# A change to a kernel

A Trainium2 kernel in Tile for eight cores. Each change is traced through the code before it is run; then its result is given, and at the end why.

## The inputs

From the reference program:

~~~python
D_MODEL = 1024
BATCH = 1
SEQ = 1024
DEPTH = 1
FOX_HEADS = 8
FOX_HEAD_DIM = 64
FOX_WIDTH = FOX_HEADS * FOX_HEAD_DIM
Q_BLOCK = 128
GLA_HEADS = 4
GLA_KEY_DIM = 64
GLA_VAL_DIM = 128
GLA_K_WIDTH = GLA_HEADS * GLA_KEY_DIM
GLA_V_WIDTH = GLA_HEADS * GLA_VAL_DIM
GLA_GATE_RANK = 16
GLA_TAU = 16.0
GLA_CHUNK = 64
POOL_WINDOWS = (2, 4, 8, 16)
POOL_GROUPS = len(POOL_WINDOWS)
POOL_GROUP_DIM = 128
POOL_WIDTH = POOL_GROUPS * POOL_GROUP_DIM
N_BRANCHES = 3
RMS_EPS = 1e-6
IN_SPLITS = (FOX_WIDTH, FOX_WIDTH, FOX_WIDTH, FOX_HEADS,
             GLA_K_WIDTH, GLA_K_WIDTH, GLA_V_WIDTH, GLA_GATE_RANK,
             POOL_WIDTH,
             FOX_WIDTH, GLA_V_WIDTH, POOL_WIDTH,
             N_BRANCHES * D_MODEL)
IN_WIDTH = sum(IN_SPLITS)
kernel_name = 'hybrid_fox_gla_pool_gated_block'
_drawn_inputs = setup_float32
def setup_float32(seed: int = 0) -> dict:
    key = jax.random.key(0)
    ks = jax.random.split(key, 18)
    f32 = jnp.float32
    def nrm(k, shape, std):
        return jax.random.normal(k, shape, f32) * std
    return {
        'x': nrm(ks[0], (BATCH, SEQ, D_MODEL), 1.0),
        'c': nrm(ks[1], (BATCH, D_MODEL), 1.0),
        'w_ada': nrm(ks[2], (DEPTH, D_MODEL, 3 * D_MODEL), 0.5 * D_MODEL ** -0.5),
        'b_ada': nrm(ks[3], (DEPTH, 3 * D_MODEL), 0.01),
        'g_pre': 1.0 + nrm(ks[4], (DEPTH, D_MODEL), 0.1),
        'g_post': 1.0 + nrm(ks[5], (DEPTH, D_MODEL), 0.1),
        'w_in': nrm(ks[6], (DEPTH, D_MODEL, IN_WIDTH), D_MODEL ** -0.5),
        'b_forget': 2.0 + nrm(ks[7], (DEPTH, FOX_HEADS), 0.5),
        'w_gla_gate': nrm(ks[8], (DEPTH, GLA_GATE_RANK, GLA_K_WIDTH), GLA_GATE_RANK ** -0.5),
        'b_gla_gate': nrm(ks[9], (DEPTH, GLA_K_WIDTH), 0.1),
        'g_gla_norm': 1.0 + nrm(ks[10], (DEPTH, GLA_V_WIDTH), 0.1),
        'w_pool': nrm(ks[11], (DEPTH, POOL_GROUPS, POOL_GROUP_DIM, POOL_GROUP_DIM), POOL_GROUP_DIM ** -0.5),
        'pool_scale': 1.0 + nrm(ks[12], (DEPTH, POOL_WIDTH), 0.1),
        'w_br_fox': nrm(ks[13], (DEPTH, FOX_WIDTH, D_MODEL), FOX_WIDTH ** -0.5),
        'w_br_gla': nrm(ks[14], (DEPTH, GLA_V_WIDTH, D_MODEL), GLA_V_WIDTH ** -0.5),
        'w_br_pool': nrm(ks[15], (DEPTH, POOL_WIDTH, D_MODEL), POOL_WIDTH ** -0.5),
        'w_out': nrm(ks[16], (DEPTH, D_MODEL, D_MODEL), D_MODEL ** -0.5),
    }
def setup_float32(seed=0):
    import zlib
    import numpy as np
    out = dict(_drawn_inputs(seed))
    spreads = {}
    factors = {'b_ada': 4.411, 'b_gla_gate': 5.77, 'g_gla_norm': 2.82, 'pool_scale': 3.156}
    for name, (base, spread) in spreads.items():
        noise = np.random.default_rng([zlib.crc32(name.encode()), seed]).standard_normal(out[name].shape)
        drawn = base * np.exp(spread * noise) if base else spread * noise
        out[name] = jnp.asarray(drawn.astype(out[name].dtype))
    for name, factor in factors.items():
        out[name] = (out[name] * factor).astype(out[name].dtype)
    return out
def setup_inputs():
    return {k: jnp.asarray(v).astype(jnp.bfloat16) for k, v in setup_float32(0).items()}
~~~

## The kernel

This version passes the check below. Parts that the changes do not touch are left out, as marked.

~~~python
import numpy as np
import ml_dtypes
from contextlib import ExitStack
import concourse.bass as bass
from concourse import mybir
BF = mybir.dt.bfloat16
F32 = mybir.dt.float32
ACTF = mybir.ActivationFunctionType
ALU = mybir.AluOpType
AX = mybir.AxisListType
GROUPS = [list(range(8))]
HEAD = ("core_a", "core_b")
# ... lines 13 to 17 left out
O_M = 4632
# ... lines 19 to 29 left out
def _consts():
    idx = np.arange(128)
    ident = np.eye(128, dtype=np.float32)
    mask_s = np.where(idx[None, :] > idx[:, None], -1e30, 0.0)
    mask_t = mask_s.T
    tri = (idx[:, None] <= idx[None, :]).astype(np.float32)
    ones = np.ones((128, 128), np.float32)
    sel = np.zeros((128, 3, 128), np.float32)
    for k, r in enumerate((5, 6, 7)):
        sel[r, k, :] = 1.0
    cb = np.concatenate([ident, mask_s, mask_t, tri, ones, sel.reshape(128, 384)], axis=1)
    cf = np.concatenate([tri, ones, ident[:, :8]], axis=1)
    bands = np.zeros((4, 128, 2, 144), np.float32)
    for g, w in enumerate((2, 4, 8, 16)):
        tp = idx[:, None]
        t = np.arange(144)[None, :]
        win = ((t - w < tp) & (tp <= t)).astype(np.float32)
        eye = (tp == t).astype(np.float32)
        bands[g, :, 0] = win / np.minimum(t + 1, w) - eye
        bands[g, :, 1] = win / w - eye
    b16 = ml_dtypes.bfloat16
    return cb.astype(b16), cf.astype(np.float32), bands.reshape(4 * 128, 288).astype(b16)
def kernel(tc, ins, outs):
    nc = tc.nc
    out = outs[0]
    x, w_in = ins["x"], ins["w_in"]
    cb_np, cf_np, band_np = _consts()
    cb_d = nc.inline_tensor(cb_np, name="cb_const")
    cf_d = nc.inline_tensor(cf_np, name="cf_const")
    band_d = nc.inline_tensor(band_np, name="band_const")
    pid = nc.partition_id()
    head = pid // 2
    half = pid % 2
    with (
        tc.sbuf_pool(name="const", bufs=1) as cp,
        tc.psum_pool(name="pbig", bufs=3) as pbig,
        tc.psum_pool(name="psm", bufs=2) as psm,
        ExitStack() as st,
    ):
        def big():
            return pbig.tile([128, 1024], F32, name="big")
        def small():
            return psm.tile([128, 512], F32, name="small")
        c_col = cp.tile([128, 8], BF, name="c_col")
        bada = cp.tile([128, 3], BF, name="bada")
        cb = cp.tile([128, 8 * 128], BF, name="cb")
        ident = cp.tile([128, 128], BF, name="ident")
        cf = cp.tile([128, 264], F32, name="cf")
        band = cp.tile([128, 2, 144], BF, name="band")
        gpre = cp.tile([128, 8], BF, name="gpre")
        bfor = cp.tile([128, 1], BF, name="bfor")
        bgla = cp.tile([128, 1], BF, name="bgla")
        ggla = cp.tile([128, 1], BF, name="ggla")
        pscale = cp.tile([64, 1], BF, name="pscale")
        wgate = cp.tile([128, 128], BF, name="wgate")
        wpool = cp.tile([128, 64], BF, name="wpool")
        ident = ident[:]
        mask_s = cb[:, 128:256]
        mask_t = cb[:, 256:384]
        tri = cb[:, 384:512]
        ones = cb[:, 512:640]
        CT = 464
        CN = 321
        wh = cp.tile([128, 8, CT], BF, name="wh")
        wn = cp.tile([128, 8, CN], BF, name="wn")
        hT = cp.tile([128, 8, 1024], BF, name="hT")
        hT_own = cp.tile([128, 8, 128], BF, name="hT_own")
        nat = cp.tile([128, 8, 384], BF, name="nat")
        wbr = cp.tile([128, 3, 4, 1024], BF, name="wbr")
        oga = [cp.tile([128, 4, 128], BF, name=f"oga{b}") for b in range(3)]
        macc = cp.tile([128, 8, 128], BF, name="macc")
        wmp = st.enter_context(tc.sbuf_pool(name="wmp", bufs=3, reuse_waits="tile"))
        wp = st.enter_context(tc.sbuf_pool(name="work", bufs=1, reuse_waits="tile"))
        def f4(name):
            return wp.tile([128, 1024], F32, name=name, tag="f4", bufs=4)
        def tmp(name):
            return wp.tile([128, 1024], BF, name=name, tag="tmp", bufs=3)
        def big16(name):
            return wmp.tile([128, 8, 1024], BF, name=name, tag="big16")
        xs = big16("xs")
        wada = wp.tile([128, 8, 384], BF, name="wada", tag="ada")
        nc.scalar.preload_act_table_set("natural_log_exp_and_others")
        nc.scalar.dma_start(out=c_col[:], in_=ins["c"][0, :].rearrange("(k p) -> p k", p=128), allow_slow_non_contiguous=True)
# ... lines 113 to 127 stand in the diff
        wcols(wn[:, :, 256:320], O_FV + pid * 64, 64)
# ... lines 129 to 134 stand in the diff
        nc.sync.dma_start(out=wgate[64:80, 64:128], in_=ins["w_gla_gate"][0])
        nc.sync.dma_start(out=bfor[:], in_=ins["b_forget"][:, :].to_broadcast([128, 1]))
        wcols(wh[:, :, 208:272], O_FQ + pid * 64, 64)
        wcols(wh[:, :, 272:336], O_FK + pid * 64, 64)
        nc.sync.dma_start(out=cf[:], in_=cf_d[:])
        wcols(wh[:, :, 336:400], O_ZF + pid * 64, 64)
        wcols(wh[:, :, 400:464], O_ZG + pid * 64, 64)
        nc.sync.dma_start(out=cb[:], in_=cb_d[:])
        wcols(wh[:, :, 0:64], O_GQ + head * 64, 64)
        wcols(wh[:, :, 64:128], O_GK + head * 64, 64)
        nc.sync.dma_start(out=band[:], in_=band_d[bass.ds(head * 128, 128), :].rearrange("p (a b) -> p a b", a=2))
        nc.sync.dma_start(out=wpool[:], in_=ins["w_pool"][0, 0])
        nc.sync.dma_start(out=ggla[64:128, :], in_=ins["g_gla_norm"][0, :].unsqueeze(1))
        nc.sync.dma_start(out=pscale[:], in_=ins["pool_scale"][0, :].unsqueeze(1))
        wms = {}
        def load_wm(b):
            wms[b] = big16("wm")
            c0 = O_M + (2, 1, 0)[b] * 1024
            for k in range(0, 8, 4):
                nc.sync.dma_start(out=wms[b][:, k:k + 4, :], in_=w_in[0, k * 128:(k + 4) * 128, c0:c0 + 1024].rearrange("(k p) c -> p k c", p=128))
        def load_wbr(b):
            nc.sync.dma_start(out=wbr[:, b], in_=ins[("w_br_pool", "w_br_gla", "w_br_fox")[b]][0].rearrange("(p j) d -> p j d", j=4))
        for b in range(3):
            load_wm(b)
        for b in range(3):
            load_wbr(b)
        gpost = wp.tile([128, 1024], BF, name="gpost")
        x_own = wp.tile([128, 1024], BF, name="x_own")
        nc.sync.dma_start(out=gpost[:], in_=ins["g_post"][:, :].to_broadcast([128, 1024]))
        nc.sync.dma_start(out=x_own[:], in_=x[0, bass.ds(pid * 128, 128), :])
        e_c = cp.tile([128, 8], F32, name="e_c")
        r_c = cp.tile([128, 8], F32, name="r_c")
        sc = cp.tile([128, 8], BF, name="sc")
        mcol = cp.tile([128, 3], F32, name="mcol")
        modc = cp.tile([128, 8, 3], F32, name="modc")
        acol = cp.tile([128, 8], F32, name="acol")
        ssq = cp.tile([128, 8], F32, name="ssq")
        rstd = cp.tile([128, 8], F32, name="rstd")
        lnt = cp.tile([128, 8], F32, name="lnt")
        eps = cp.tile([128, 1], F32, name="eps")
# ... lines 175 to 181 stand in the diff
            nc.vector.tensor_tensor(sc[:], r_c[:], c_col[:], ALU.mult)
            pts = {}
            xn = {}
            def sumsq(i, eng):
                junk = f4("junk")
                if eng is nc.scalar:
                    nc.scalar.activation(junk[:], xs[:, i, :], ACTF.Square, accum_out=ssq[:, i:i + 1])
                else:
                    eng.scalar_tensor_tensor(junk[:], xs[:, i, :], 1.0, xs[:, i, :], ALU.mult, ALU.mult, accum_out=ssq[:, i:i + 1])
            def stat(g):
                sl = slice(2 * g, 2 * g + 2)
                nc.scalar.activation(lnt[:, sl], ssq[:, sl], ACTF.Ln, scale=1.0 / 1024, bias=eps[:])
                nc.scalar.activation(rstd[:, sl], lnt[:, sl], ACTF.Exp, scale=-0.5)
            def norm(i, eng):
# ... lines 196 to 202 stand in the diff
                dst = hT[:, :, i * 128:(i + 1) * 128]
                if eng is nc.scalar:
                    nc.scalar.copy(dst, pts[i][:, 0:8, :])
                else:
                    eng.tensor_copy(dst, pts[i][:, 0:8, :])
# ... lines 208 to 218 stand in the diff
                    nc.tensor.matmul(psm_mod[:, s:s + 1], wada[:, k, s * 128:(s + 1) * 128], sc[:, k:k + 1], start=(k == 0), stop=(k == 7))
# ... lines 220 to 504 stand in the diff
                        dt = q * 4 + e
# ... lines 506 to 542 stand in the diff
                inc = cc.remote_dma_broadcast_einops(every[:], fin[:], remote_sem=recv, repeat="R p f -> S p R f")
                cc.wait_inc(recv, inc, acquire=[every[:]])
            nc.sync.dma_start(out=out[0].rearrange("(r p) d -> p r d", p=128), in_=every[:])
~~~

## The check

Each version is built for the chip and then run in the instruction-level simulator with its race detector on. The run must end, and the outputs must be finite and agree with the reference within bounds. A version can fail by a data race, a semaphore race, a deadlock, NaN or inf, wrong values, a read of memory that it has not written, or a refusal by the build. The simulator fills memory that was never written with NaN and refuses most reads of bytes that still belong to an earlier tile. Tile gives a tile its slot at its first write; tiles of one tag take their slots in the order in which the code first writes them, while other ready work may be reordered; a deadlock over slots is found when the kernel is built.

## Change 1, to the kernel above

~~~diff
--- before.py
+++ after.py
@@ -113,15 +113,17 @@
         nc.sync.dma_start(out=wada[:], in_=ins["w_ada"][0].rearrange("(k p) c -> p k c", p=128))
         nc.scalar.dma_start(out=ident, in_=cb_d[:, 0:128])
         nc.scalar.dma_start(out=bada[:], in_=ins["b_ada"][0, :].rearrange("(s p) -> p s", p=128), allow_slow_non_contiguous=True)
-        for i in range(8):
+        def load_x(i):
             nc.sync.dma_start(out=xs[:, i, :], in_=x[0, i * 128:(i + 1) * 128, :])
-        nc.sync.dma_start(out=gpre[:], in_=ins["g_pre"][0, :].rearrange("(k p) -> p k", p=128), allow_slow_non_contiguous=True)
         def wcols(dst, off, n):
             nc.sync.dma_start(
                 out=dst,
                 in_=w_in[0, :, bass.ds(off, n)].rearrange("(k p) c -> p k c", p=128),
                 allow_slow_non_contiguous=True,
             )
+        for i in range(4):
+            load_x(i)
+        nc.sync.dma_start(out=gpre[:], in_=ins["g_pre"][0, :].rearrange("(k p) -> p k", p=128), allow_slow_non_contiguous=True)
         wcols(wh[:, :, 128:192], O_ZP + pid * 64, 64)
         wcols(wh[:, :, 192:208], O_LR, 16)
         wcols(wn[:, :, 320:321], O_FF + pid, 1)
@@ -129,6 +131,8 @@
         wcols(wn[:, :, 128:192], O_GV + head * 128 + (64 - half * 64), 64)
         wcols(wn[:, :, 192:256], O_GV + pid * 64, 64)
         wcols(wn[:, :, 0:128], O_PU + head * 128, 128)
+        for i in range(4, 8):
+            load_x(i)
         nc.sync.dma_start(out=bgla[0:64, :], in_=ins["b_gla_gate"][0, :].unsqueeze(1))
         nc.sync.dma_start(out=bgla[64:128, :], in_=ins["b_gla_gate"][0, :].unsqueeze(1))
         nc.sync.dma_start(out=wgate[64:80, 0:64], in_=ins["w_gla_gate"][0])
@@ -175,7 +179,7 @@
         nc.gpsimd.memset(eps[:], 1e-6)
         modf = modc[:].rearrange("p r s -> p (r s)")
         ET = mybir.EngineType
-        with tc.manual_schedule(engines={ET.PE, ET.Activation, ET.DVE}):
+        with tc.manual_schedule(engines={ET.Activation, ET.DVE}):
             nc.scalar.activation(e_c[:], c_col[:], ACTF.Exp, scale=-1.0)
             nc.vector.tensor_scalar(e_c[:], e_c[:], 1.0, None, ALU.add)
             nc.vector.reciprocal(r_c[:], e_c[:])
@@ -196,7 +200,7 @@
                 xn[i] = wp.tile([128, 1024], BF, name="xn", tag="xn", bufs=4)
                 eng.tensor_scalar(xn[i][:], xs[:, i, :], rstd[:, i:i + 1], None, ALU.mult)
             def trans(i):
-                pts[i] = psm.tile([128, 8, 128], BF, name="small") if i % 2 else pbig.tile([128, 16, 128], BF, name="big")
+                pts[i] = psm.tile([128, 8, 128], BF, name="small") if i % 2 and i < 4 else pbig.tile([128, 16, 128], BF, name="big")
                 for k in range(8):
                     nc.tensor.transpose(pts[i][:, k, :], xn[i][:, k * 128:(k + 1) * 128], ident)
             def evac(i, eng):
@@ -208,11 +212,23 @@
             def modulate(h):
                 for k in range(8):
                     hs = hT[:, k, h * 512:(h + 1) * 512]
-                    if k % 3 == 2:
+                    if k % 4 == 3:
                         nc.scalar.activation(hs, hs, ACTF.Identity, scale=acol[:, k:k + 1], bias=modf[:, k:k + 1])
                     else:
                         nc.vector.tensor_scalar(hs, hs, acol[:, k:k + 1], modf[:, k:k + 1], ALU.mult, ALU.add)
-            V, A, G = nc.vector, nc.scalar, nc.gpsimd
+            V, A = nc.vector, nc.scalar
+            qa = wp.tile([128, 1024], BF, name="qa")
+            ka = wp.tile([128, 1024], BF, name="ka")
+            ff = cp.tile([128, 8], F32, name="ff")
+            sgn = cp.tile([128, 1], F32, name="sgn")
+            zer = cp.tile([128, 8], F32, name="zer")
+            lfx = cp.tile([128, 8], F32, name="lfx")
+            gsc = cp.tile([128, 1], F32, name="gsc")
+            eps4 = cp.tile([128, 1], F32, name="eps4")
+            bglaf = cp.tile([128, 1], F32, name="bglaf")
+            nbgla = cp.tile([128, 1], F32, name="nbgla")
+            bforf = cp.tile([128, 1], F32, name="bforf")
+            pscf = cp.tile([64, 1], F32, name="pscf")
             psm_mod = big()
             for s in range(3):
                 for k in range(8):
@@ -220,285 +236,300 @@
             sumsq(0, A)
             sumsq(1, V)
             nc.vector.tensor_tensor(mcol[:], psm_mod[:, 0:3], bada[:], ALU.add)
-        with tc.collective(replica_groups=GROUPS, shared_outs=[modc[:]], sems=1) as cc:
-            (recv,) = cc.sems
-            inc = cc.remote_dma_broadcast_einops(modc[:], mcol[:], remote_sem=recv, repeat="R p f -> S p R f")
-            cc.wait_inc(recv, inc, acquire=[modc[:]])
-        with tc.manual_schedule(engines={ET.PE, ET.Activation, ET.DVE}):
+            with tc.collective(replica_groups=GROUPS, shared_outs=[modc[:]], sems=1) as cc:
+                (recv,) = cc.sems
+                inc = cc.remote_dma_broadcast_einops(modc[:], mcol[:], remote_sem=recv, repeat="R p f -> S p R f")
+                cc.wait_inc(recv, inc, acquire=[modc[:]])
+            G = nc.gpsimd
+            G.memset(qa[64:96, :], 0.0)
+            G.memset(qa[64:66, :], 1.0)
+            G.memset(ka[64:96, :], 0.0)
+            G.memset(ka[96:97, :], 1.0)
+            G.memset(nat[:, :, 320:384], 1.0)
+            G.memset(sgn[0:64, :], -1.0 / 16)
+            G.memset(sgn[64:128, :], 1.0 / 16)
+            G.memset(zer[:], 0.0)
+            G.memset(lfx[:], 0.0)
+            G.memset(gsc[0:64, :], 0.5)
+            G.memset(eps4[:], 4e-6)
+            G.tensor_copy(bglaf[:], bgla[:])
+            G.tensor_scalar(nbgla[:], bgla[:], -1.0, None, ALU.mult)
+            G.tensor_copy(bforf[:], bfor[:])
+            G.tensor_scalar(pscf[:], pscale[:], 0.5, None, ALU.mult)
+            G.tensor_scalar(gsc[64:128, :], ggla[64:128, :], 0.5, None, ALU.mult)
             stat(0)
+            sumsq(2, A)
             sumsq(3, V)
-            sumsq(2, A)
             norm(0, V)
-            norm(1, G)
+            norm(1, V)
             trans(0)
             trans(1)
             stat(1)
-            sumsq(4, A)
-            sumsq(5, V)
             norm(2, V)
-            norm(3, G)
+            norm(3, V)
             trans(2)
             trans(3)
             evac(0, V)
             evac(1, A)
+            evac(2, V)
+            evac(3, A)
+            nc.vector.scalar_tensor_tensor(acol[:], modf[:, 8:16], 1.0, gpre[:], ALU.add, ALU.mult)
+            modulate(0)
+            def proj_h(ps, c0, c1, h):
+                for k in range(8):
+                    nc.tensor.matmul(ps[0:c1 - c0, h * 512:(h + 1) * 512], wh[:, k, c0:c1], hT[:, k, h * 512:(h + 1) * 512], start=(k == 0), stop=(k == 7))
+            def nat_block(t):
+                ps = small()
+                for k in range(8):
+                    nc.tensor.matmul(ps[:, 0:321], hT[:, k, t * 128:(t + 1) * 128], wn[:, k, :], start=(k == 0), stop=(k == 7))
+                V.tensor_copy(ff[:, t:t + 1], ps[:, 320:321])
+                A.copy(nat[:, t, 0:320], ps[:, 0:320])
+            def filler(b, q):
+                ps = small()
+                for e in range(4):
+                    col = (q * 4 + e) * 128
+                    for k in range(8):
+                        nc.tensor.matmul(ps[:, e * 128:(e + 1) * 128], wms[b][:, k, col:col + 128], hT_own[:, k, :], start=(k == 0), stop=(k == 7))
+                V.tensor_copy(tg[:, b, q * 4:(q + 1) * 4, :], ps[:].rearrange("p (a b) -> p a b", a=4))
+            p_zl = big()
+            glr = wp.tile([128, 1024], BF, name="glr")
+            proj_h(p_zl, 128, 208, 0)
+            sumsq(4, A)
+            sumsq(5, V)
+            stat(2)
+            A.copy(glr[0:80, 0:512], p_zl[0:80, 0:512])
             sumsq(6, A)
-            stat(2)
             sumsq(7, V)
             norm(4, V)
-            norm(5, G)
+            norm(5, V)
             trans(4)
             trans(5)
-            evac(2, V)
-            evac(3, A)
             stat(3)
             norm(6, V)
             norm(7, V)
             trans(6)
             trans(7)
-            nc.vector.scalar_tensor_tensor(acol[:], modf[:, 8:16], 1.0, gpre[:], ALU.add, ALU.mult)
-            modulate(0)
+            nat_block(0)
             evac(4, V)
             evac(5, A)
+            nat_block(1)
             evac(6, V)
             evac(7, A)
             modulate(1)
-        nc.vector.tensor_copy(hT_own[:], hT[:, :, bass.ds(pid * 128, 128)])
-        def proj_h(ps, c0, c1, h):
-            for k in range(8):
-                nc.tensor.matmul(ps[0:c1 - c0, h * 512:(h + 1) * 512], wh[:, k, c0:c1], hT[:, k, h * 512:(h + 1) * 512], start=(k == 0), stop=(k == 7))
-        def proj_t(c0, c1):
-            ps = big()
-            for h in range(2):
-                proj_h(ps, c0, c1, h)
-            return ps
-        with tc.manual_schedule(engines={ET.Activation}):
-            qa = wp.tile([128, 1024], BF, name="qa")
-            ka = wp.tile([128, 1024], BF, name="ka")
-            nc.gpsimd.memset(qa[64:96, :], 0.0)
-            nc.gpsimd.memset(qa[64:66, :], 1.0)
-            nc.gpsimd.memset(ka[64:96, :], 0.0)
-            nc.gpsimd.memset(ka[96:97, :], 1.0)
-            nc.gpsimd.memset(nat[:, :, 320:384], 1.0)
-            ff = cp.tile([128, 8], F32, name="ff")
-            def nat_block(t):
-                ps = small()
-                for k in range(8):
-                    nc.tensor.matmul(ps[:, 0:321], hT[:, k, t * 128:(t + 1) * 128], wn[:, k, :], start=(k == 0), stop=(k == 7))
-                nc.vector.tensor_copy(ff[:, t:t + 1], ps[:, 320:321])
-                nc.scalar.copy(nat[:, t, 0:320], ps[:, 0:320])
-            p_zl = big()
-            glr = wp.tile([128, 1024], BF, name="glr")
-            proj_h(p_zl, 128, 208, 0)
-            nc.scalar.copy(glr[0:80, 0:512], p_zl[0:80, 0:512])
-            for t in range(4):
-                nat_block(t)
+            nat_block(2)
+            nat_block(3)
             proj_h(p_zl, 128, 208, 1)
-            nc.scalar.copy(glr[0:80, 512:1024], p_zl[0:80, 512:1024])
+            A.copy(glr[0:80, 512:1024], p_zl[0:80, 512:1024])
             p_gl = big()
             for h in range(2):
                 nc.tensor.matmul(p_gl[:, h * 512:(h + 1) * 512], wgate[64:80, :], glr[64:80, h * 512:(h + 1) * 512], start=True, stop=True)
-            bglaf = cp.tile([128, 1], F32, name="bglaf")
-            nc.vector.tensor_copy(bglaf[:], bgla[:])
-            nbgla = cp.tile([128, 1], F32, name="nbgla")
-            nc.vector.tensor_scalar(nbgla[:], bgla[:], -1.0, None, ALU.mult)
             ga = f4("ga")
             gm = f4("gm")
-            nc.scalar.activation(ga[:], p_gl[:], ACTF.Abs, bias=bglaf[:])
-            nc.scalar.activation(gm[:], p_gl[:], ACTF.Relu, scale=-1.0, bias=nbgla[:])
+            A.activation(ga[:], p_gl[:], ACTF.Abs, bias=bglaf[:])
+            A.activation(gm[:], p_gl[:], ACTF.Relu, scale=-1.0, bias=nbgla[:])
+            V.tensor_copy(hT_own[:], hT[:, :, bass.ds(pid * 128, 128)])
             nat_block(4)
-            nc.scalar.activation(ga[:], ga[:], ACTF.Exp, scale=-1.0)
+            A.activation(ga[:], ga[:], ACTF.Exp, scale=-1.0)
             nat_block(5)
-            nc.scalar.activation(ga[:], ga[:], ACTF.Ln, bias=1.0)
+            A.activation(ga[:], ga[:], ACTF.Ln, bias=1.0)
             nat_block(6)
             nat_block(7)
             cum = f4("cum")[:].rearrange("p (a b) -> p a b", a=8)
             cumf = cum.rearrange("p a b -> p (a b)")
-            nc.vector.tensor_tensor_scan(cumf, gm[:], ga[:], 0.0, ALU.add, ALU.add)
+            V.tensor_tensor_scan(cumf, gm[:], ga[:], 0.0, ALU.add, ALU.add)
+            fa = cp.tile([128, 8], F32, name="fa")
+            fm = cp.tile([128, 8], F32, name="fm")
+            lf = cp.tile([128, 8], F32, name="lf")
+            A.activation(fa[:], ff[:], ACTF.Abs, bias=bforf[:])
+            V.tensor_scalar(fm[:], ff[:], bforf[:], 0.0, ALU.add, ALU.min)
+            A.activation(fa[:], fa[:], ACTF.Exp, scale=-1.0)
+            A.activation(fa[:], fa[:], ACTF.Ln, bias=1.0)
+            V.tensor_tensor(lf[:], fm[:], fa[:], ALU.subtract)
+            V.tensor_tensor_scan(lfx[:, 1:8], lf[:, 0:7], zer[:, 0:7], 0.0, ALU.add, ALU.add)
+            p_f = small()
+            nc.tensor.matmul(p_f[:, 0:8], cf[:, 0:128], lf[:], start=True, stop=False)
+            nc.tensor.matmul(p_f[:, 0:8], cf[:, 128:256], lfx[:], start=False, stop=True)
+            hl = cp.tile([128, 8, 2], BF, name="hl")
+            V.tensor_scalar(hl[:, :, 0], p_f[:, 0:8], -1.0, None, ALU.mult)
+            V.scalar_tensor_tensor(hl[:, :, 1], p_f[:, 0:8], -1.0, hl[:, :, 0], ALU.mult, ALU.subtract)
+            p_fqk = big()
+            proj_h(p_fqk, 208, 336, 0)
+            proj_h(p_fqk, 208, 336, 1)
+            p_hl = big()
+            for i in range(8):
+                nc.tensor.matmul(p_hl[0:2, i * 128:(i + 1) * 128], hl[:, i, :], ident, start=True, stop=True)
+            A.copy(ka[64:66, :], p_hl[0:2, :])
+            A.mul(qa[0:64, :], p_fqk[0:64, :], 0.125)
+            A.copy(ka[0:64, :], p_fqk[64:128, :])
             rel = f4("rel")[:].rearrange("p (a b) -> p a b", a=8)
-            nc.vector.tensor_tensor(rel, cum, cum[:, :, 63:64].to_broadcast([128, 8, 128]), ALU.subtract)
+            V.tensor_tensor(rel, cum, cum[:, :, 63:64].to_broadcast([128, 8, 128]), ALU.subtract)
             relf = rel.rearrange("p a b -> p (a b)")
-            nc.vector.tensor_scalar(relf, relf, -1280.0, 1280.0, ALU.max, ALU.min)
-            sgn = cp.tile([128, 1], F32, name="sgn")
-            nc.gpsimd.memset(sgn[0:64, :], -1.0 / 16)
-            nc.gpsimd.memset(sgn[64:128, :], 1.0 / 16)
+            V.tensor_scalar(relf, relf, -1280.0, 1280.0, ALU.max, ALU.min)
             dif = cp.tile([64, 3, 8], F32, name="dif")
             dec = cp.tile([64, 3, 8], F32, name="dec")
             last = cum[0:64, :, 127]
             mid = cum[0:64, :, 63]
-            nc.vector.tensor_copy(dif[:, 0, 0:1], cum[0:64, 0, 127:128])
-            nc.vector.tensor_tensor(dif[:, 0, 1:8], cum[0:64, 1:8, 127], cum[0:64, 0:7, 127], ALU.subtract)
-            nc.vector.tensor_tensor(dif[:, 1, :], last, mid, ALU.subtract)
-            nc.vector.tensor_copy(dif[:, 2, 0:1], cum[0:64, 0, 63:64])
-            nc.vector.tensor_tensor(dif[:, 2, 1:8], cum[0:64, 1:8, 63], cum[0:64, 0:7, 127], ALU.subtract)
-            p_fqk = proj_t(208, 336)
-            nc.scalar.mul(qa[0:64, :], p_fqk[0:64, :], 0.125)
-            nc.scalar.copy(ka[0:64, :], p_fqk[64:128, :])
-            bforf = cp.tile([128, 1], F32, name="bforf")
-            nc.vector.tensor_copy(bforf[:], bfor[:])
-            fa = cp.tile([128, 8], F32, name="fa")
-            fm = cp.tile([128, 8], F32, name="fm")
-            lf = cp.tile([128, 8], F32, name="lf")
-            lfx = cp.tile([128, 8], F32, name="lfx")
-            zer = cp.tile([128, 8], F32, name="zer")
-            nc.gpsimd.memset(zer[:], 0.0)
-            nc.gpsimd.memset(lfx[:], 0.0)
-            nc.scalar.activation(fa[:], ff[:], ACTF.Abs, bias=bforf[:])
-            nc.vector.tensor_scalar(fm[:], ff[:], bforf[:], 0.0, ALU.add, ALU.min)
-            nc.scalar.activation(fa[:], fa[:], ACTF.Exp, scale=-1.0)
-            nc.scalar.activation(fa[:], fa[:], ACTF.Ln, bias=1.0)
-            nc.vector.tensor_tensor(lf[:], fm[:], fa[:], ALU.subtract)
-            nc.vector.tensor_tensor_scan(lfx[:, 1:8], lf[:, 0:7], zer[:, 0:7], 0.0, ALU.add, ALU.add)
-            p_f = small()
-            nc.tensor.matmul(p_f[:, 0:8], cf[:, 0:128], lf[:], start=True, stop=False)
-            nc.tensor.matmul(p_f[:, 0:8], cf[:, 128:256], lfx[:], start=False, stop=True)
-            hl = cp.tile([128, 8, 2], BF, name="hl")
-            nc.vector.tensor_scalar(hl[:, :, 0], p_f[:, 0:8], -1.0, None, ALU.mult)
-            nc.vector.scalar_tensor_tensor(hl[:, :, 1], p_f[:, 0:8], -1.0, hl[:, :, 0], ALU.mult, ALU.subtract)
-            p_hl = big()
-            for i in range(8):
-                nc.tensor.matmul(p_hl[0:2, i * 128:(i + 1) * 128], hl[:, i, :], ident, start=True, stop=True)
-            nc.scalar.copy(ka[64:66, :], p_hl[0:2, :])
-            nc.scalar.activation(relf, relf, ACTF.Exp, scale=sgn[:])
-            nc.scalar.activation(dec[:], dif[:], ACTF.Exp, scale=-1.0 / 16)
+            V.tensor_copy(dif[:, 0, 0:1], cum[0:64, 0, 127:128])
+            V.tensor_tensor(dif[:, 0, 1:8], cum[0:64, 1:8, 127], cum[0:64, 0:7, 127], ALU.subtract)
+            V.tensor_tensor(dif[:, 1, :], last, mid, ALU.subtract)
+            V.tensor_copy(dif[:, 2, 0:1], cum[0:64, 0, 63:64])
+            V.tensor_tensor(dif[:, 2, 1:8], cum[0:64, 1:8, 63], cum[0:64, 0:7, 127], ALU.subtract)
+            A.activation(relf, relf, ACTF.Exp, scale=sgn[:])
+            A.activation(dec[:], dif[:], ACTF.Exp, scale=-1.0 / 16)
+            A.preload_act_table_set("exp_and_others")
             nm = cp.tile([128, 8], BF, name="nm")
-            for i in range(8):
+            def s_pass(i):
                 w = (i + 1) * 128
-                ps = big()
+                ps = small() if i < 4 else big()
                 for h in range(0, w, 512):
                     e = min(w, h + 512)
                     diag = e == w
                     nc.tensor.matmul(ps[:, h:e], qa[0:66, i * 128:(i + 1) * 128], ka[0:66, h:e], start=True, stop=not diag, skip_group_check=True)
                     if diag:
                         nc.tensor.matmul(ps[:, w - 128:w], ident, mask_s, start=False, stop=True, skip_group_check=True)
-                nc.vector.tensor_reduce(nm[:, i:i + 1], ps[:, 0:w], AX.X, ALU.max, negate=True)
-            p_nm = big()
-            for i in range(8):
-                nc.tensor.matmul(p_nm[0:1, i * 128:(i + 1) * 128], nm[:, i:i + 1], ident, start=True, stop=True)
-            p_z = proj_t(336, 464)
-            nc.scalar.preload_act_table_set("exp_and_others")
+                V.tensor_reduce(nm[:, i:i + 1], ps[:, 0:w], AX.X, ALU.max, negate=True)
+            p_z = big()
+            proj_h(p_z, 336, 464, 0)
+            proj_h(p_z, 336, 464, 1)
             thz = f4("thz")
             thp = f4("thp")
             szp = wp.tile([64, 1024], BF, name="szp")
             sz = wp.tile([128, 1024], BF, name="sz")
-            nc.scalar.activation(thz[:], p_z[:], ACTF.Tanh, scale=0.5)
-            nc.vector.scalar_tensor_tensor(sz[:], thz[:], 1.0, p_z[:], ALU.add, ALU.mult)
-            nc.scalar.activation(thp[0:64, :], glr[0:64, :], ACTF.Tanh, scale=0.5)
-            nc.vector.scalar_tensor_tensor(szp[:], thp[0:64, :], 1.0, glr[0:64, :], ALU.add, ALU.mult)
-            pscf = cp.tile([64, 1], F32, name="pscf")
-            nc.vector.tensor_scalar(pscf[:], pscale[:], 0.5, None, ALU.mult)
-            gsc = cp.tile([128, 1], F32, name="gsc")
-            nc.gpsimd.memset(gsc[0:64, :], 0.5)
-            nc.vector.tensor_scalar(gsc[64:128, :], ggla[64:128, :], 0.5, None, ALU.mult)
-            nc.vector.tensor_scalar(sz[:], sz[:], gsc[:], None, ALU.mult)
-            p_qk = proj_t(0, 128)
+            tg = wp.tile([128, 3, 8, 128], BF, name="tg", tag="ada")
+            for i in range(4):
+                s_pass(i)
+            A.activation(thz[:], p_z[:], ACTF.Tanh, scale=0.5)
+            V.scalar_tensor_tensor(sz[:], thz[:], 1.0, p_z[:], ALU.add, ALU.mult)
+            A.activation(thp[0:64, :], glr[0:64, :], ACTF.Tanh, scale=0.5)
+            for i in range(4, 8):
+                s_pass(i)
+            p_qk = big()
+            proj_h(p_qk, 0, 128, 0)
+            proj_h(p_qk, 0, 128, 1)
+            p_nm = big()
+            for i in range(8):
+                nc.tensor.matmul(p_nm[0:1, i * 128:(i + 1) * 128], nm[:, i:i + 1], ident, start=True, stop=True)
+            A.copy(qa[96:97, :], p_nm[0:1, :])
             qq = wp.tile([64, 1024], BF, name="qq")
             kk = wp.tile([64, 1024], BF, name="kk")
-            nc.vector.scalar_tensor_tensor(qq[:], p_qk[0:64, :], 0.125, relf[0:64, :], ALU.mult, ALU.mult)
-            nc.vector.tensor_tensor(kk[:], p_qk[64:128, :], relf[64:128, :], ALU.mult)
-            nc.scalar.copy(qa[96:97, :], p_nm[0:1, :])
+            V.scalar_tensor_tensor(qq[:], p_qk[0:64, :], 0.125, relf[0:64, :], ALU.mult, ALU.mult)
+            V.tensor_tensor(kk[:], p_qk[64:128, :], relf[64:128, :], ALU.mult)
+            V.tensor_scalar(sz[:], sz[:], gsc[:], None, ALU.mult)
             pT = [wp.tile([128, 1024 - j * 128], BF, name=f"pT{j}") for j in range(8)]
-            for j in range(8):
+            def st_pass(j):
                 lo = j * 128
-                ps = big()
+                base = 0 if j < 4 else 512
+                ps = big() if j < 4 else small()
                 first = True
                 for h in range(2):
                     a, e = max(lo, h * 512), (h + 1) * 512
                     if a >= e:
                         continue
-                    nc.tensor.matmul(ps[:, a:e], ka[0:97, lo:lo + 128], qa[0:97, a:e], start=True, stop=not first, skip_group_check=True)
+                    nc.tensor.matmul(ps[:, a - base:e - base], ka[0:97, lo:lo + 128], qa[0:97, a:e], start=True, stop=not first, skip_group_check=True)
                     if first:
-                        nc.tensor.matmul(ps[:, lo:lo + 128], ident, mask_t, start=False, stop=True, skip_group_check=True)
+                        nc.tensor.matmul(ps[:, lo - base:lo - base + 128], ident, mask_t, start=False, stop=True, skip_group_check=True)
                     first = False
-                nc.scalar.activation(pT[j][:], ps[:, lo:1024], ACTF.Exp)
-            nc.scalar.preload_act_table_set("natural_log_exp_and_others")
+                A.activation(pT[j][:], ps[:, lo - base:1024 - base], ACTF.Exp)
+            filler(0, 0)
+            p_kt = psm.tile([128, 8, 64], BF, name="small")
+            for c in range(8):
+                nc.tensor.transpose(p_kt[:, c, :], kk[:, c * 128:(c + 1) * 128], cb[0:64, 0:64])
+            kkn = wp.tile([128, 8, 64], BF, name="kkn")
+            V.tensor_copy(kkn[:], p_kt[:])
+            for j in range(4):
+                st_pass(j)
+            p_u = big()
+            for c in range(8):
+                nc.tensor.matmul(p_u[0:64, c * 128:(c + 1) * 128], kkn[:, c, :], nat[:, c, 128:256], start=True, stop=True)
+            ub = f4("ub")[0:64, :].rearrange("p (a b) -> p a b", a=8)
+            V.tensor_tensor(ub, p_u[0:64, :].rearrange("p (a b) -> p a b", a=8), dec[:, 1, :].unsqueeze(2).to_broadcast([64, 8, 128]), ALU.mult)
+            for j in range(4, 8):
+                st_pass(j)
+            for c in range(1, 7):
+                V.scalar_tensor_tensor(ub[:, c, :], ub[:, c - 1, :], dec[:, 0, c:c + 1], ub[:, c, :], ALU.mult, ALU.add)
+            sb = wp.tile([64, 7, 128], BF, name="sb")
+            V.tensor_tensor(sb[:], ub[:, 0:7, :], dec[:, 2, 1:8].unsqueeze(2).to_broadcast([64, 7, 128]), ALU.mult)
+            A.preload_act_table_set("natural_log_exp_and_others")
             p_pv = big()
             rl = f4("rl")
             rl0 = f4("rl0")[0:64, :]
             ft1 = tmp("ft1")[0:64, :]
             og_f = wp.tile([64, 1024], BF, name="og_f")
-            for h in range(2):
+            def pv(h):
                 js = range(4 * h + 4)
                 hs = slice(h * 512, (h + 1) * 512)
                 for j in js:
                     a, e = max(j * 128, h * 512), (h + 1) * 512
                     nc.tensor.matmul(p_pv[:, a:e], nat[:, j, 256:384], pT[j][:, a - j * 128:e - j * 128], start=(j == 0), stop=(j == js[-1]), skip_group_check=True)
-                nc.scalar.activation(rl[64:128, hs], p_pv[64:128, hs], ACTF.Ln)
-                nc.scalar.activation(rl0[:, hs], rl[64:128, hs], ACTF.Exp, scale=-1.0)
-                nc.vector.tensor_tensor(ft1[:, hs], p_pv[0:64, hs], rl0[:, hs], ALU.mult)
-                nc.vector.tensor_tensor(og_f[:, hs], ft1[:, hs], sz[0:64, hs], ALU.mult)
+                A.activation(rl[64:128, hs], p_pv[64:128, hs], ACTF.Ln)
+                A.activation(rl0[:, hs], rl[64:128, hs], ACTF.Exp, scale=-1.0)
+                V.tensor_tensor(ft1[:, hs], p_pv[0:64, hs], rl0[:, hs], ALU.mult)
+                V.tensor_tensor(og_f[:, hs], ft1[:, hs], sz[0:64, hs], ALU.mult)
             def exchange(b, src):
                 with tc.collective(replica_groups=GROUPS, shared_outs=[oga[b][:]], sems=1) as cc:
                     (recv,) = cc.sems
                     inc = cc.remote_dma_broadcast_einops(
                         oga[b][:], src, remote_sem=recv, rearrange="R (p j) (S t) -> S (R p) j t", sizes={"j": 4, "t": 128})
                     cc.wait_inc(recv, inc, acquire=[oga[b][:]])
+            p_sc = big()
+            for c in range(8):
+                nc.tensor.matmul(p_sc[:, c * 128:(c + 1) * 128], kk[:, c * 128:(c + 1) * 128], qq[:, c * 128:(c + 1) * 128], start=True, stop=True)
+            scm = tmp("scm")[:].rearrange("p (a b) -> p a b", a=8)
+            V.tensor_tensor(scm, p_sc[:].rearrange("p (a b) -> p a b", a=8), tri.unsqueeze(1).to_broadcast([128, 8, 128]), ALU.mult)
+            pv(0)
+            pv(1)
+            exchange(2, og_f[:])
+            p_og = big()
+            for c in range(8):
+                nc.tensor.matmul(p_og[:, c * 128:(c + 1) * 128], nat[:, c, 128:256], scm[:, c, :], start=(c % 4 == 0), stop=False, skip_group_check=True)
+            for c in range(1, 8):
+                nc.tensor.matmul(p_og[:, c * 128:(c + 1) * 128], sb[:, c - 1, :], qq[:, c * 128:(c + 1) * 128], start=False, stop=True, skip_group_check=True)
+            osq = tmp("osq")
+            A.activation(osq[:], p_og[:], ACTF.Square)
+            p_ss = big()
+            for h in range(2):
+                nc.tensor.matmul(p_ss[:, h * 512:(h + 1) * 512], ones, osq[:, h * 512:(h + 1) * 512], start=True, stop=True)
+            grs = f4("grs")
+            A.activation(grs[64:128, :], p_ss[64:128, :], ACTF.Ln, scale=1.0 / 128, bias=eps[64:128, :])
+            A.activation(grs[64:128, :], grs[64:128, :], ACTF.Exp, scale=-0.5)
+            filler(0, 1)
             p_d = big()
             for i in range(8):
                 nc.tensor.matmul(p_d[:, i * 128:(i + 1) * 128], nat[:, i, 0:128], band[:, min(i, 1), 0:128], start=(i % 4 == 0), stop=True, skip_group_check=True)
                 if i:
                     nc.tensor.matmul(p_d[:, i * 128:i * 128 + 16], nat[:, i - 1, 0:128], band[:, min(i - 1, 1), 128:144], start=False, stop=True, skip_group_check=True)
             dT = tmp("dT")
-            nc.scalar.copy(dT[:], p_d[:])
+            A.copy(dT[:], p_d[:])
+            gt1 = tmp("gt1")
+            og_g = wp.tile([128, 1024], BF, name="og_g")
+            V.tensor_tensor(gt1[64:128, :], p_og[64:128, :], grs[64:128, :], ALU.mult)
+            V.tensor_tensor(og_g[64:128, :], gt1[64:128, :], sz[64:128, :], ALU.mult)
+            exchange(1, og_g[64:128, :])
             p_o = big()
             for h in range(2):
                 nc.tensor.matmul(p_o[0:64, h * 512:(h + 1) * 512], wpool[:], dT[:, h * 512:(h + 1) * 512], start=True, stop=True)
             og_p = wp.tile([64, 1024], BF, name="og_p")
-            nc.vector.scalar_tensor_tensor(og_p[:], p_o[0:64, :], pscf[:], szp[:], ALU.mult, ALU.mult)
+            V.scalar_tensor_tensor(szp[:], thp[0:64, :], 1.0, glr[0:64, :], ALU.add, ALU.mult)
+            V.scalar_tensor_tensor(og_p[:], p_o[0:64, :], pscf[:], szp[:], ALU.mult, ALU.mult)
             exchange(0, og_p[:])
-            exchange(2, og_f[:])
-            p_kt = psm.tile([128, 8, 64], BF, name="small")
-            for c in range(8):
-                nc.tensor.transpose(p_kt[:, c, :], kk[:, c * 128:(c + 1) * 128], cb[0:64, 0:64])
-            kkn = wp.tile([128, 8, 64], BF, name="kkn")
-            nc.vector.tensor_copy(kkn[:], p_kt[:])
-            p_sc = big()
-            for c in range(8):
-                nc.tensor.matmul(p_sc[:, c * 128:(c + 1) * 128], kk[:, c * 128:(c + 1) * 128], qq[:, c * 128:(c + 1) * 128], start=True, stop=True)
-            scm = tmp("scm")[:].rearrange("p (a b) -> p a b", a=8)
-            nc.vector.tensor_tensor(scm, p_sc[:].rearrange("p (a b) -> p a b", a=8), tri.unsqueeze(1).to_broadcast([128, 8, 128]), ALU.mult)
-            p_u = big()
-            for c in range(8):
-                nc.tensor.matmul(p_u[0:64, c * 128:(c + 1) * 128], kkn[:, c, :], nat[:, c, 128:256], start=True, stop=True)
-            ub = f4("ub")[0:64, :].rearrange("p (a b) -> p a b", a=8)
-            nc.vector.tensor_tensor(ub, p_u[0:64, :].rearrange("p (a b) -> p a b", a=8), dec[:, 1, :].unsqueeze(2).to_broadcast([64, 8, 128]), ALU.mult)
-            for c in range(1, 7):
-                nc.vector.scalar_tensor_tensor(ub[:, c, :], ub[:, c - 1, :], dec[:, 0, c:c + 1], ub[:, c, :], ALU.mult, ALU.add)
-            sb = wp.tile([64, 7, 128], BF, name="sb")
-            nc.vector.tensor_tensor(sb[:], ub[:, 0:7, :], dec[:, 2, 1:8].unsqueeze(2).to_broadcast([64, 7, 128]), ALU.mult)
-            p_og = big()
-            for c in range(8):
-                nc.tensor.matmul(p_og[:, c * 128:(c + 1) * 128], nat[:, c, 128:256], scm[:, c, :], start=(c % 4 == 0), stop=False, skip_group_check=True)
-            for c in range(1, 8):
-                nc.tensor.matmul(p_og[:, c * 128:(c + 1) * 128], sb[:, c - 1, :], qq[:, c * 128:(c + 1) * 128], start=False, stop=True, skip_group_check=True)
-            osq = tmp("osq")
-            nc.scalar.activation(osq[:], p_og[:], ACTF.Square)
-            p_ss = big()
-            for h in range(2):
-                nc.tensor.matmul(p_ss[:, h * 512:(h + 1) * 512], ones, osq[:, h * 512:(h + 1) * 512], start=True, stop=True)
-            grs = f4("grs")
-            nc.scalar.activation(grs[64:128, :], p_ss[64:128, :], ACTF.Ln, scale=1.0 / 128, bias=eps[64:128, :])
-            nc.scalar.activation(grs[64:128, :], grs[64:128, :], ACTF.Exp, scale=-0.5)
-            gt1 = tmp("gt1")
-            og_g = wp.tile([128, 1024], BF, name="og_g")
-            nc.vector.tensor_tensor(gt1[64:128, :], p_og[64:128, :], grs[64:128, :], ALU.mult)
-            nc.vector.tensor_tensor(og_g[64:128, :], gt1[64:128, :], sz[64:128, :], ALU.mult)
-            exchange(1, og_g[64:128, :])
-            tg = wp.tile([128, 3, 8, 128], BF, name="tg", tag="ada")
-            for b in range(3):
-                for q in range(2):
-                    ps = small()
-                    for e in range(4):
-                        col = (q * 4 + e) * 128
-                        for k in range(8):
-                            nc.tensor.matmul(ps[:, e * 128:(e + 1) * 128], wms[b][:, k, col:col + 128], hT_own[:, k, :], start=(k == 0), stop=(k == 7))
-                    nc.vector.tensor_copy(tg[:, b, q * 4:(q + 1) * 4, :], ps[:].rearrange("p (a b) -> p a b", a=4))
+            filler(1, 0)
+            filler(1, 1)
+            filler(2, 0)
+            filler(2, 1)
             wout = big16("wout")
             nc.sync.dma_start(out=wout[:], in_=ins["w_out"][0].rearrange("(k p) d -> p k d", p=128))
-            for b in (0, 2, 1):
-                nc.scalar.activation(tg[:, b], tg[:, b], ACTF.Tanh, scale=0.5)
-            nc.scalar.preload_act_table_set("natural_log_exp_and_others")
+            for b in (2, 1, 0):
+                A.activation(tg[:, b], tg[:, b], ACTF.Tanh, scale=0.5)
+            A.preload_act_table_set("natural_log_exp_and_others")
+            gcol = cp.tile([128, 8], BF, name="gcol")
+            V.tensor_copy(gcol[:], modf[:, 16:24])
+            pg = big()
+            for k in range(8):
+                nc.tensor.matmul(pg[:, k * 128:(k + 1) * 128], gcol[:, k:k + 1].to_broadcast([128, 128]), ident, start=True, stop=True)
+            gg = f4("gg")
+            V.tensor_tensor(gg[:], pg[:], gpost[:], ALU.mult)
             ytmp = tmp("ytmp")[:].rearrange("p (a b) -> p a b", a=8)
-            for b in (0, 2, 1):
+            for b in (2, 1, 0):
                 for q in range(2):
                     ps = small()
                     for e in range(4):
@@ -506,37 +537,27 @@
                         for j in range(4):
                             nc.tensor.matmul(ps[:, e * 128:(e + 1) * 128], wbr[:, b, j, dt * 128:(dt + 1) * 128], oga[b][:, j, :], start=(j == 0), stop=(j == 3))
                     sl = slice(q * 4, q * 4 + 4)
-                    dst = macc if b == 0 else ytmp
-                    nc.vector.scalar_tensor_tensor(dst[:, sl, :], tg[:, b, sl, :], 1.0, ps[:].rearrange("p (a b) -> p a b", a=4), ALU.add, ALU.mult)
-                    if b:
-                        nc.vector.tensor_tensor(macc[:, sl, :], ytmp[:, sl, :], macc[:, sl, :], ALU.add)
+                    dst = macc if b == 2 else ytmp
+                    V.scalar_tensor_tensor(dst[:, sl, :], tg[:, b, sl, :], 1.0, ps[:].rearrange("p (a b) -> p a b", a=4), ALU.add, ALU.mult)
+                    if b != 2:
+                        V.tensor_tensor(macc[:, sl, :], ytmp[:, sl, :], macc[:, sl, :], ALU.add)
             mT = macc
-            gcol = cp.tile([128, 8], BF, name="gcol")
-            nc.vector.tensor_copy(gcol[:], modf[:, 16:24])
-            pg = big()
-            for k in range(8):
-                nc.tensor.matmul(pg[:, k * 128:(k + 1) * 128], gcol[:, k:k + 1].to_broadcast([128, 128]), ident, start=True, stop=True)
-            gg = f4("gg")
-            nc.vector.tensor_tensor(gg[:], pg[:], gpost[:], ALU.mult)
             p_out = big()
-            for k in range(8):
-                for h in range(2):
-                    nc.tensor.matmul(p_out[:, h * 512:(h + 1) * 512], mT[:, k, :], wout[:, k, h * 512:(h + 1) * 512], start=(k == 0), stop=(k == 7))
             oss = cp.tile([128, 2], F32, name="oss")
+            os1 = cp.tile([128, 1], F32, name="os1")
+            ors = cp.tile([128, 1], F32, name="ors")
             junk2 = wp.tile([128, 512], BF, name="junk2")
-            for h in range(2):
-                nc.scalar.activation(junk2[:], p_out[:, h * 512:(h + 1) * 512], ACTF.Square, accum_out=oss[:, h:h + 1])
-            os1 = cp.tile([128, 1], F32, name="os1")
-            nc.vector.tensor_tensor(os1[:], oss[:, 0:1], oss[:, 1:2], ALU.add)
-            eps4 = cp.tile([128, 1], F32, name="eps4")
-            nc.gpsimd.memset(eps4[:], 4e-6)
-            ors = cp.tile([128, 1], F32, name="ors")
-            nc.scalar.activation(ors[:], os1[:], ACTF.Ln, scale=1.0 / 1024, bias=eps4[:])
-            nc.scalar.activation(ors[:], ors[:], ACTF.Exp, scale=-0.5)
             fin = wp.tile([128, 1024], BF, name="fin")
             ft = f4("ft")
-            nc.vector.scalar_tensor_tensor(ft[:], p_out[:], ors[:], gg[:], ALU.mult, ALU.mult)
-            nc.vector.tensor_tensor(fin[:], ft[:], x_own[:], ALU.add)
+            for h in range(2):
+                for k in range(8):
+                    nc.tensor.matmul(p_out[:, h * 512:(h + 1) * 512], mT[:, k, :], wout[:, k, h * 512:(h + 1) * 512], start=(k == 0), stop=(k == 7))
+                A.activation(junk2[:], p_out[:, h * 512:(h + 1) * 512], ACTF.Square, accum_out=oss[:, h:h + 1])
+                V.tensor_tensor(ft[:, h * 512:(h + 1) * 512], p_out[:, h * 512:(h + 1) * 512], gg[:, h * 512:(h + 1) * 512], ALU.mult)
+            V.tensor_tensor(os1[:], oss[:, 0:1], oss[:, 1:2], ALU.add)
+            A.activation(ors[:], os1[:], ACTF.Ln, scale=1.0 / 1024, bias=eps4[:])
+            A.activation(ors[:], ors[:], ACTF.Exp, scale=-0.5)
+            V.scalar_tensor_tensor(fin[:], ft[:], ors[:], x_own[:], ALU.mult, ALU.add)
             every = big16("every")
             with tc.collective(replica_groups=GROUPS, shared_outs=[every[:]], sems=1) as cc:
                 (recv,) = cc.sems
~~~

### Trace

1. Hunks in order.
 - x loads split 0–3 and 4–7 around the `wcols` loads (`xs`, sync queue).
 - `manual_schedule` loses PE, and one block now spans the rest of the printed kernel on ACT and DVE.
 - `trans`: i = 5, 7 move from tag "small" to "big".
 - `modulate` splits by k % 4.
 - `qa`, `ka`, `ff`, `sgn`, `zer`, `lfx`, `gsc`, `eps4`, `bglaf`, `nbgla`, `bforf`, `pscf` are declared early and mostly filled on GpSimd.
 - The mod collective moves inside the block.
 - x half 1 interleaves with `p_zl` and `nat_block`.
 - `s_pass` i < 4 and `st_pass` j ≥ 4 use small tiles.
 - Fillers, GLA, exchanges (now 2, 1, 0), gg and the epilogue are reordered.

2. x loads. Does any reader meet an unloaded column? `sumsq(4..7)` and `norm(4..7)` read `xs[:, i, :]`; each row is still written by `load_x(i)`. `wm2` takes the slot of `xs` after `norm(7)`. What `norm(7)` needs (x, `gpre`, `wh[128:208]`, `wada`) is issued on sync before `load_wm`. No cycle there.

3. GpSimd block. Operands are SBUF only, so the PSUM ban in the Trainium skill's PSUM page is kept. `bgla` has both halves loaded, `ggla` 64:128, `pscale` 64 rows. `gsc[0:64]` is memset and `gsc[64:128]` computed, so all 128 rows exist. `lfx` is zeroed before the scan writes columns 1:8. `qa` rows 66–95 are 0, 64–65 are 1, row 96 comes from `p_nm`; `ka` row 96 is 1 and rows 64–65 come from `p_hl`. Every row of 0:97 has a writer.

4. Big tag, three slots, first trips. `psm_mod` B1, pts[0] B2, pts[2] B3. `p_zl` takes B1 after the `mcol` add. pts[4] takes B2 after `evac(0, V)`, pts[5] B3 after `evac(2, V)`. `p_zl` stays live until the second `glr` copy, so pts[6] needs `evac(4, V)`.

5. Does that close a cycle? DVE order is `norm(6)`, `norm(7)`, the ff copy of `nat_block(0)`, `evac(4)`. The ff copy waits for the matmuls of `nat_block(0)`, which the code writes after `trans(6)` on PE. With PE in code order, `trans(6)` would wait for `evac(4)` behind it for ever. But the diff takes `ET.PE` out of the engines, so PE work that is ready may go ahead. `nat_block(0)` uses tag "small", whose slots are freed by `evac(1, A)` and `evac(3, A)`, and needs only `modulate(0)` and `wn`. It is ready, so `evac(4)` follows and then `trans(6)`.

6. pts[7] takes B3 after `evac(5, A)`; ACT has only the `nat` copy of block 0 in front of it. `nat_block(1)` takes the other small slot. `evac(6, V)` waits for ff(1) and `trans(6)`, both reachable. `p_gl` takes the slot of pts[6]. The xn tag has 4 slots: xn[4..7] wait for `trans(0..3)`, done earlier.

7. f4, four slots. Eight junk tiles are writes only and rotate. ga, gm, cum, rel fill four; the scan frees ga and gm, `dif` frees cum. thz and thp follow; ub takes the slot of cum. `kk` frees rel and the `sz` product frees thz, both earlier on DVE than ub. rl and rl0 take those two. thp is held until the late `szp`; with thp, rl, rl0, grs takes the slot of ub, freed by `sb`. Four live, none waiting on itself. gg and ft come after releases.

8. tmp, three slots: scm is written before ft1, then osq. dT takes scm's slot after the first `p_og` matmuls, or ft1's after `og_f`. gt1 takes the other. ytmp follows. tag "ada": tg and wada are each 3072 bf16; wada's readers end with `psm_mod`, and filler(0, 0) is much later.

9. `s_pass` shapes: i = 3 gives w = 512, which fits a small tile [128, 512]; i = 0 gives 128. i = 4 gives w = 640 in big: bank 0 whole, then 512:640 with the mask. `st_pass`: j = 3 writes 384:512 with the mask, then 512:1024. j = 4 has a = 512, e = 512 for h = 0, skipped; h = 1 writes 0:512 and the mask at 0:128. j = 7 writes 384:512 and Exp reads 384:512, the 128 columns of pT[7]. Bounds hold.

10. Late big tiles: `p_z` is released by `sz` on DVE ahead of the `s_pass(4)` reduce, and thz precedes it on ACT. `p_qk` and `p_nm` go to DVE and ACT with no wait on later work. `p_sc` is freed by scm, `p_pv` by ft1 and Ln. `p_og` and `p_ss` are live while `p_d` uses the third slot; grs frees `p_ss` and `p_o` uses it. No cycle.

11. PSUM accumulation with PE unordered: could a start clear a group still open? The skill says `first_mm` clears the bank's bits in the written quadrants. `psm_mod` has three groups in one bank, but all read the single `wada` load and the one `sc` instruction, so they become ready together in code order. `p_og`: the nat matmuls all wait on one scm instruction, and `sb` for column c overlaps the nat write of c, so it follows it; c = 4 starts bank 1 ahead of c = 5. A different interleaving has no printed line that produces it.

12. Branch loop: b = 2 writes macc, b = 1 and 0 add ytmp; `wbr`, `tg` and `oga` share index b, so the sum is unchanged. Epilogue: ft = p_out·gg per half, then ft·ors + x_own, the same formula as p_out·ors·gg + x_own. ACT and DVE both read one bank of `p_out`; Tile orders same-bank pairs within a tensor.

13. wout waits on filler(0, ·) for a big16 slot, `every` on a later filler; both fillers precede. The mod collective only needs mcol, computed on DVE before it. `hT_own` follows `modulate(1)` with its dynamic slice on DVE in code order. Every `proj_t` use is replaced.

14. Weighing: the riskiest point is the wait of `trans(6)` on `evac(4)` behind `nat_block(0)`; the line `engines={ET.Activation, ET.DVE}` closes it by leaving PE free. Some risk remains in how the scheduler ranks PE work and in the collective inside the manual block. No fault is established, so a pass is expected, with deadlock as the likeliest alternative.

Verdict before the run: it passes the check (chance of passing: 77 in 100).

### Result

The version passed the check.

## Why change 1 passed

A near version deadlocked:

~~~text
concourse.bass_interp.DeadlockException: Deadlock detected!
Tile small_407 (needed by I-408, InstMatmult from kernel.py::284) is waiting for a slot of tag 'small' (without tag= or offset=, a tile's tag is its name) of pool 'psm' (bufs=2); all of that tag's slots are held by small_374, small_398.
Tile big_472 (needed by I-473, InstMatmult from kernel.py::325) is waiting for a slot of tag 'big' (without tag= or offset=, a tile's tag is its name) of pool 'pbig' (bufs=3); all of that tag's slots are held by big_340, big_365, big_389.
[cut]
~~~

From that version to this one:

~~~diff
--- before.py
+++ after.py
@@ -201,5 +201,5 @@
                 eng.tensor_scalar(xn[i][:], xs[:, i, :], rstd[:, i:i + 1], None, ALU.mult)
             def trans(i):
-                pts[i] = psm.tile([128, 8, 128], BF, name="small") if i % 2 else pbig.tile([128, 16, 128], BF, name="big")
+                pts[i] = psm.tile([128, 8, 128], BF, name="small") if i % 2 and i < 4 else pbig.tile([128, 16, 128], BF, name="big")
                 for k in range(8):
                     nc.tensor.transpose(pts[i][:, k, :], xn[i][:, k * 128:(k + 1) * 128], ident)
~~~

It could most easily have broken at the second half of x, where ACT and DVE keep code order. `nat_block(0)` is written between `trans(7)` and `evac(4, V)`, so its `ff` copy precedes `evac(4, V)` on DVE and its `nat` copy precedes `evac(5, A)` on ACT. It must therefore get a slot of tag "small" before either evacuation runs.

The line that allows this is `if i % 2 and i < 4`. Only pts[1] and pts[3] use "small", and `evac(1, A)` and `evac(3, A)` free both slots early. pts[5] and pts[7] go to "big", where pts[6] and pts[7] wait for their slots only on `evac(4, V)` and `evac(5, A)`. PE is outside the manual schedule, so `nat_block(0)` can pass the waiting `trans(6)`.

Without `and i < 4`, pts[5] and pts[7] hold both "small" slots. By the diff's line numbers, line 284 of the message is the matmul of `nat_block`. The steps from big_365 to small_374, from big_389 to small_398 and from small_398 to small_407 are nine each, one tile and its eight transposes, so small_374 and small_398 are pts[5] and pts[7], and small_407 is `nat_block(0)`. `evac(5, A)` then stands behind a copy that waits for that tile. The "big" line is the consequence: p_zl, pts[4] and pts[6] hold the three slots, their releases stand behind the same copies on ACT and DVE, and `p_gl` (line 325) waits. That slots are given in first-write order comes from the check's text; that ACT and DVE keep code order is read from `tc.manual_schedule` and fits the message.

On a chip. No chip run of this version is shown, and a pass in the simulator leaves that open.

The trace in hindsight. The forecast was right. Steps 5 and 6 decided it: they name the slots freed by `evac(1, A)` and `evac(3, A)` and the freedom of PE, and the near version fails exactly where those slots are missing. They credit `engines={ET.Activation, ET.DVE}` for this; the `i < 4` of `trans` is equally needed, and step 14 leaves it out. Step 11 rests partly on a guess about PE order within `psm_mod` and `p_og`. The later use of tag "small", such as by `s_pass(0)` to `s_pass(3)`, `filler`, `p_kt` and `st_pass(4)` to `st_pass(7)`, was not counted for slots; the pass settles that no slot deadlock arises there, as well as the doubt in step 14 about the scheduler and the collective.

To carry over. When new work is interleaved between a tile's producer and its evacuation under a manual engine order, count the slots of the tag that the new work needs and check that at least as many are not held by a tile whose evacuation is written later on the same engine.
